# A change to a kernel

A Trainium2 kernel in raw Bass. Each change is traced through the code before it is run; then its result is given, and at the end why.

## The inputs

From the reference program:

~~~python
D_MODEL = 1024
BATCH = 1
SEQ = 256
DEPTH = 2
HEAD_DIM = 64
BLOCK = 128
LRU_WIDTH = D_MODEL // 2
LRU_BLOCKS = 8
LRU_BLOCK = LRU_WIDTH // LRU_BLOCKS
CONV_WIDTH = 4
LRU_C = 8.0
FOX_HEADS = (D_MODEL // 2) // HEAD_DIM
DIL_HEADS = (D_MODEL // 2) // HEAD_DIM
DIL_PATTERN = ((128, 1), (512, 4), (2048, 16))
SWA_Q_HEADS = (D_MODEL // 2) // HEAD_DIM
SWA_KV_HEADS = 2
SWA_WINDOW = 128
MEM_LEN = 256
XA_HEADS = 4
XA_HEAD_DIM = D_MODEL // XA_HEADS
D_FF = 4 * D_MODEL
ROPE_THETA = 10000.0
EPS = 1e-6
N_EVEN = (DEPTH + 1) // 2
N_ODD = DEPTH // 2
FOX_W = FOX_HEADS * HEAD_DIM
DIL_W = DIL_HEADS * HEAD_DIM
SWA_QW = SWA_Q_HEADS * HEAD_DIM
SWA_KW = SWA_KV_HEADS * HEAD_DIM
AB_IN = 2 * LRU_WIDTH + 3 * FOX_W + FOX_HEADS
AB_MIX = LRU_WIDTH + FOX_W
CD_IN = 3 * DIL_W + SWA_QW + 2 * SWA_KW
CD_MIX = DIL_W + SWA_QW
DEPTH_2 = 1
GRID_W = 64
N_Q_HEADS = 8
N_KV_HEADS = 2
ATTN_WIDTH = N_Q_HEADS * HEAD_DIM
KV_WIDTH = N_KV_HEADS * HEAD_DIM
Q_BLOCK = 128
DN_HEADS = 8
def setup_inputs(seed=0):
    out = dict(first_inputs(seed))
    for name, value in second_inputs(seed + 1).items():
        if name != "x":
            out[name + "_2"] = value
    return out
def setup_inputs(seed=0):
    import zlib
    import numpy as np
    out = dict(_drawn_inputs(seed))
    spreads = {}
    factors = {'lru_b_a': 8.0,
     'lru_b_i': 3.425,
     'cd_sink': 8.0,
     'xa_norm': 3.073,
     'b_ada_2': 5.005,
     'norm1_w_2': 3.358,
     'q_norm_w_2': 8.0,
     'k_norm_w_2': 8.0,
     'dn_norm_w_2': 7.719,
     'norm2_w_2': 3.332}
    for name, (base, spread) in spreads.items():
        noise = np.random.default_rng([zlib.crc32(name.encode()), seed]).standard_normal(out[name].shape)
        drawn = base * np.exp(spread * noise) if base else spread * noise
        out[name] = __import__('jax').numpy.asarray(drawn.astype(out[name].dtype))
    for name, factor in factors.items():
        out[name] = (out[name] * factor).astype(out[name].dtype)
    return out
~~~

## The kernel

This version passes the check below. Parts that the changes do not touch are left out, as marked.

~~~python
import itertools
import math
from contextlib import ExitStack
import numpy as np
import concourse.bass as bass
from concourse import mybir
F32 = mybir.dt.float32
ALU = mybir.AluOpType
ACT = mybir.ActivationFunctionType
AX = mybir.AxisListType
P = 128
S = 256
D = 1024
DC = D // P
# ... lines 15 to 17 left out
HD = 64
NE = 16
CAP = 2 * S // NE
EG = P // CAP
# ... lines 22 to 25 left out
UNIT = DC * 512
NB = 32
COLS = {}
NCOL = 0
# ... lines 30 to 38 left out
NCON = 0
# ... lines 40 to 47 left out
        at, n = CONS[name]
# ... lines 49 to 135 left out
def program(nc, a, out, plan):
    ctx = ExitStack()
    with ctx:
# ... lines 139 to 144 left out
        cols, cons, small_w = sb("cols", NCOL), sb("cons", NCON), sb("small_w", 64 + 256 + 128)
        arena, lru_w_, rtp = sb("arena", 13104), sb("lru_w", 1024), sb("root_pairs", 1024)
        more, rt, rs, sml = sb("more", 1280), sb("root", S), sb("rstd", S), sb("sml", 856)
        extra = sb("extra", UNIT)
        pb = ctx.enter_context(nc.psum_tensor("pb", [P, 8, 512], F32))
# ... lines 150 to 156 left out
        def col(name, i=0, n=1):
            at = COLS[name][0] + i
            return cols[:, at:at + n]
        def con(name, *shape):
            return view(cons, CONS[name][0], *(shape or (CONS[name][1],)))
        ident, ones, eps = con("ident"), con("ones"), con("eps")
        cum, neg = con("cum", 2, P), con("neg", 2, P)
        ehd = con("ehd", DC, 16)
        LATE, DEAD, LAST = CONS["rot1"][0], CONS["rot2"][0], NCON - UNIT // 2
        w_f, w_rt, w_ba = view(small_w, 0, DC, 8), view(small_w, 64, DC, NE), view(small_w, 192, DC, 32)
        xT, hT, memT = view(xTt, 0, DC, S), view(hTt, 0, DC, S), view(side, 0, DC, S)
# ... lines 168 to 176 left out
        fz = [arena[0:8, 1024 + S * i:1024 + S * (i + 1)] for i in range(4)]
# ... lines 178 to 229 left out
        beta, gl, gct, ekd = small(2, NE), small(2, NE), small(2, NE), small(2, NE)
# ... lines 231 to 288 left out
        small_in, late_in, lru_w_in = sem("small_loaded"), sem("constants_loaded"), sem("lru_w_loaded")
# ... lines 290 to 308 left out
        sp_abs, sp_exp, f_ready = sem("softplus_abs"), sem("softplus_exp"), sem("forget_cumulated")
# ... lines 310 to 353 left out
        HALF = (slice(0, 4), slice(4, 8))
        TOK = (slice(0, P), slice(P, S))
        FEAT = (slice(0, S), slice(S, 2 * S))
# ... lines 357 to 375 left out
        def block_of(layer, which):
            rows_ = kT if which == "k" else qT
            at_ = 4 * (which != "q0")
            return [rows_[:, at_ + 2 * f:at_ + 2 * f + 2, TOK[t]] for t in range(TT) for f in range(2)]
        ROTATED = [qT[:, 0:2, :], qT[:, 2:4, :], kT[:, 0:2, :], kT[:, 2:4, :], qT[:, 4:6, :], qT[:, 6:8, :], kT[:, 4:6, :]]
        def mixer_block(which):
            at_ = 4 if which == "kc" else 8
            return [zr[:, at_ + 2 * f:at_ + 2 * f + 2, TOK[t]] for t in range(TT) for f in range(2)]
# ... lines 384 to 392 left out
        pr3 = view(arena, 4096, 2, 2, S)
        def grouped(p, e):
            return (pr, pr3)[p % 2][:, e, :, :], (nmx, mxr)[p % 2][:, e, :], (den, es)[p % 2][:, e, :]
        PAIRS = [gq[:, 0:2, :], gq[:, 2:4, :], gk]
        QROOT, QINV = rtp[:, 512:768], rtp[:, 768:1024]
        decays = ring[:, ASLOT * UNIT + 3584:ASLOT * UNIT + 4096]
        def at_n(h):
# ... lines 400 to 405 stand in the diff
                eng.wait_ge(freed[b], use)
        def outs(stage):
            step = 1 if stage in WIDE else 2
            return [f"o{FIRST_HEAD[stage] + h}" for h in range(0, HEADS[stage], step)]
        def second(d):
            return 1 - d
        def first(item):
            return FIRST_HEAD[item[0]] + 2 * item[1]
        def half(h):
            return slice(HD * (h % 2), HD * (h % 2) + HD)
        @block.tensor
        def _(pe):
            at, bank, hs = [0], [0], [0]
            def fill(name, b=None):
                if b is None:
                    b = bank[0]
                    bank[0] = (b + 1) % 4
                if taken[b]:
                    pe.wait_ge(freed[b], taken[b])
                taken[b] += 1
                fillings[name] = (b, None, taken[b])
                return pb[:, b, :]
            def mark(ins, name, complete=True, u=None):
                b, _, use = fillings[name]
                marks[b] += 1
                ins.then_inc(filled[b], 1)
                if complete:
                    fillings[name] = (b, marks[b], use)
                if u is not None:
                    unit_read[u] = (b, marks[b])
# ... lines 436 to 447 left out
            def mm(o, l, r, st, sp):
                return nc.tensor.matmul(o, l, r, start=st, stop=sp)
# ... lines 450 to 453 left out
            def columns(tag, rhs, kc=DC, ready=None, middle=None, banks=(None, None), order=None):
                w, u = take()
                nt = w.shape[2] // P
                for b in range(0, nt, 2):
                    ps = fill(f"{tag}{b // 2}", banks[b // 2])
                    for j in range(2):
                        for i, k in enumerate(order or range(kc)):
                            if ready is not None and b == 0 and j == 0:
                                ready(i)
                            last = mm(ps[:, j * S:(j + 1) * S], w[:, k, (b + j) * P:(b + j + 1) * P],
                                      rhs(k) if callable(rhs) else rhs[:, k, :], i == 0, i == kc - 1)
                    mark(last, f"{tag}{b // 2}", u=u if b + 2 >= nt else None)
                    if b == 0 and middle is not None:
                        middle()
            def raw_columns(tag, norm_tag):
# ... lines 469 to 476 left out
                columns(tag, raw, ready=ready, middle=lambda: norm_of_sum(norm_tag),
# ... lines 478 to 553 left out
            def out_product(layer, i, x):
# ... lines 555 to 575 left out
                for f in range(2):
                    for k in range(4):
                        o = side_ * S + f * P
                        last = nc.tensor.matmul(pb[:, b, o:o + P], lhs[x][:, k, f * P:(f + 1) * P], rhs[x][:, k, :],
                                                start=x in "157" and f == 0 and k == 0, stop=x not in "15" and k == 3,
                                                skip_group_check=True)
                mark(last, name, True, u if x == "3" else None)
                product_done["out", layer, i, x] = (b, marks[b])
            def between_cross(layer, h, part):
                at_ = {(2, 1): (0, "1"), (3, 0): (0, "7"), (3, 1): (1, "1")}
# ... lines 586 to 589 left out
            def paired(items, ready, between, lead, values):
                def scores(item):
# ... lines 592 to 596 left out
                    for qb in range(2):
# ... lines 598 to 602 left out
                        if stage == "fox":
                            for e in range(2):
                                at_ = HD * e + 2 * p + e
                                pick = ident[half(e), at_:at_ + 1].broadcast_to([HD, P])
# ... lines 607 to 618 left out
                def weigh(item):
# ... lines 620 to 624 left out
                    at_ = [512 + HD * (p // 2) if stage == "swa" else HD * (2 * p + e) for e in range(2)]
# ... lines 626 to 727 left out
            def quad(q):
                return slice(CAP * q, CAP * q + CAP)
# ... lines 730 to 733 left out
            def gate_up(e, between=None):
# ... lines 735 to 737 left out
                for m in range(4):
# ... lines 739 to 747 left out
                    rows_ = CAP * (e % EG)
# ... lines 749 to 767 left out
            def down(e):
                copied(pe, f"ht{e}")
                ps = fill(f"dn{e}", 3)
                for m in range(2):
                    w, u = take()
                    for i in range(4):
                        f = 4 * m + i
                        if u == NDENSE + ONCE:
                            part = (w[0], w[1][:, 0:1024], w[1][:, 1024:2048], w[2])[i].rearrange("p (q n) -> p q n", q=4)
                        elif u != NDENSE + TWICE:
                            part = w[i // 2].rearrange("p (f q n) -> p f q n", f=2, q=4)[:, i % 2]
                        for q in range(4):
                            piece = w[4 * i + q] if u == NDENSE + TWICE else part[:, q, :]
                            last = mm(ps[quad(q), 0:S], hgT[:, f % 2, (f // 2) * CAP:(f // 2 + 1) * CAP], piece,
                                      f == 0, f == 7)
                    mark(last, f"dn{e}", m == 1, u)
            def combine(e):
                copied(pe, f"dn{e}", f"pg{e}")
                for q in range(4):
                    for c in range(2):
                        last = nc.tensor.matmul(pb[:, 4 + q, c * S:(c + 1) * S], yq[quad(q), c * P:(c + 1) * P],
                                                PGq[quad(q), :], start=False, stop=False, skip_group_check=True)
            def combine_half(c):
# ... lines 791 to 794 left out
                for q in range(4):
                    ins = nc.tensor.matmul(pb[:, 4 + q, c * S:(c + 1) * S], yq[quad(q), c * P:(c + 1) * P], PGq[quad(q), :],
                                           start=False, stop=True, skip_group_check=True)
                    mark(ins, f"sum{q}")
                    summed[q, c] = marks[4 + q]
            def down_by_features(e):
                copied(pe, f"ht{e}")
                for c in range(2):
                    w, u = take()
                    ps = fill(f"last{c}", 3 if c == 0 else 0)
                    for f in range(8):
                        if c == 1 and f % 2 == 0:
                            pe.wait_ge(last_part[f // 2], 16)
                        part = w[f // 4].rearrange("p (f q n) -> p f q n", f=4, q=4)[:, f % 4]
                        for q in range(4):
                            ins = mm(ps[quad(q), 0:P], hgT[:, f % 2, (f // 2) * CAP:(f // 2 + 1) * CAP], part[:, q, :],
# ... lines 811 to 815 left out
            def begin_sums(quarters):
                for q in quarters:
                    for c in range(2):
                        last = nc.tensor.matmul(pb[:, 4 + q, c * S:(c + 1) * S], ident, xT[:, 4 * c + q, :], start=c == 0, stop=False,
                                                skip_group_check=True)
                return last
            def gate_rows():
                ps = fill("gt2_rows", 3)
                for q in range(4):
                    for c in range(2):
                        last = mm(ps[quad(q), c * P:(c + 1) * P], modc[:, 40 + 4 * c + q:41 + 4 * c + q].broadcast_to([P, CAP]), ident,
                                  True, True)
                mark(last, "gt2_rows")
            def first_unit():
# ... lines 830 to 833 left out
                for k in range(DC):
# ... lines 835 to 840 left out
                    for b in range(2):
                        for j in range(2):
                            last = nc.tensor.matmul(ps[b][:, j * S:(j + 1) * S], w[:, k, (2 * b + j) * P:(2 * b + j + 1) * P], raw_x[:, k, :],
                                                    start=k == 0 and j == 0, stop=k == DC - 1, skip_group_check=True)
                        if k == DC - 1:
                            mark(last, f"ab_u{b}", u=u if b else None)
                    if k == 2:
                        norm_of_sum("ab")
            pe.wait_ge(filler_ready, 1)
            for i in range(20):
                nc.tensor.matmul(pb[:, 3, 0:P], epsm, epsm, start=True, stop=True)
            pe.wait_ge(small_in, 32)
# ... lines 853 to 864 stand in the diff
                pe.wait_ge(uc_ready, c + 1)
                ps = fill(f"lr{c}")
                for j in range(2):
                    last = mm(ps[:, j * S:(j + 1) * S], lru_w[:, 4 * j + c, :], uc[:, c, :], True, True)
                mark(last, f"lr{c}")
            columns("ab_q", hT)
            columns("ab_k", hT)
            w, u = take()
            rows("ab_v", hT, w, u, 0, 512)
# ... lines 874 to 877 left out
            norm_of_sum("mem", hT, 4)
            copied(pe, "o6")
            project(7, final=True)
            def cross_columns(layer, which, banks, middle=None):
                w, u = take()
                cross_unit[layer, which] = u
                m = [view(t, 0, 4, S) for t in (lru_w_, rtp)] if which == "k" else [hT[:, HALF[b_], :] for b_ in range(2)]
# ... lines 885 to 891 left out
                for x in "1567423":
# ... lines 893 to 904 left out
                    for f in range(2):
                        for k in range(4):
# ... lines 907 to 909 left out
                            last = nc.tensor.matmul(ps[b][:, o:o + P], lhs[x][:, k, f * P:(f + 1) * P], rhs[x][:, k, :],
                                                    start=x in "156" and f == 0 and k == 0, stop=x not in "15" and k == 3,
                                                    skip_group_check=True)
                    mark(last, name, True, u if x == "3" else None)
                    product_done["cross", layer, which, x] = (banks[b], marks[banks[b]])
                    if x == "6" and middle is not None:
                        middle()
            def cross(layer):
                columns(f"xk{layer}_0_", raw, ready=lambda k: pe.wait_ge(mn_ready, 9 * layer + k + 1), banks=(5, 6))
                norm_of_sum(f"xa{layer}")
                cross_columns(layer, "k", (4, 7, 5))
                for i in range(2):
# ... lines 922 to 925 left out
                    rows_ = {"11": lambda k: m[0][:, k, TOK[0]], "12": lambda k: m[1][:, k, TOK[0]], "22": lambda k: m[1][:, k, TOK[1]]}
                    rows_ |= {f"s{j + 1}": lambda k, j=j: vh[j][:, k, :] for j in range(4)}
# ... lines 928 to 930 left out
                    for n, (j, l, r, sums, weights) in enumerate((((0, 0), "11", "11", 0, 0), ((3, 1), "12", "21", 0, 0),
# ... lines 932 to 940 left out
                        for k in range(4):
                            last = nc.tensor.matmul(pv[j[0]][:, FEAT[j[1]]], rows_[l](k), cols_[r](k),
# ... lines 943 to 966 left out
            def up_columns(layer, i, ready):
# ... lines 968 to 977 left out
                for x in "1567423":
# ... lines 979 to 990 left out
                    for f in range(2):
                        for k in range(4):
# ... lines 993 to 995 left out
                            last = nc.tensor.matmul(ps[b][:, o:o + P], lhs[x][:, k, f * P:(f + 1) * P], rhs[x][:, k, :],
                                                    start=x in "156" and f == 0 and k == 0, stop=x not in "15" and k == 3,
                                                    skip_group_check=True)
                    mark(last, name, True, u if x == "3" else None)
                    product_done["up", layer, i, x] = (banks[b], marks[banks[b]])
            def mlp(layer):
# ... lines 1002 to 1007 left out
                for i in range(8):
# ... lines 1009 to 1012 left out
                    rows_ = {"11": lambda k: h[:, k, TOK[0]], "12": lambda k: h[:, 4 + k, TOK[0]], "22": lambda k: h[:, 4 + k, TOK[1]]}
# ... lines 1014 to 1021 left out
                    for n in order:
# ... lines 1023 to 1029 left out
                        for k in range(4):
                            last = nc.tensor.matmul(pq[j[0]][:, FEAT[j[1]]], rows_[l](k), cols_[r](k),
                                                    start=g == 0 and k == 0 and n < 4, stop=g == 3 and k == 3,
                                                    skip_group_check=True)
# ... lines 1034 to 1046 left out
            def mixer_columns(which, banks, middle=None):
# ... lines 1048 to 1056 left out
                for x in "1567423":
# ... lines 1058 to 1069 left out
                    for f in range(2):
                        for k in range(4):
# ... lines 1072 to 1074 left out
                            last = nc.tensor.matmul(ps[b][:, o:o + P], lhs[x][:, k, f * P:(f + 1) * P], rhs[x][:, k, :],
                                                    start=x in "156" and f == 0 and k == 0, stop=x not in "15" and k == 3,
                                                    skip_group_check=True)
# ... lines 1078 to 1081 left out
            def mixer_rows():
# ... lines 1083 to 1085 left out
                rows_ = {"11": hT[:, HALF[0], TOK[0]], "12": hT[:, HALF[1], TOK[0]], "22": hT[:, HALF[1], TOK[1]],
# ... lines 1087 to 1092 left out
                for n, (x, (b, side_), l, r, weights) in enumerate(products):
# ... lines 1094 to 1097 left out
                    for k in range(4):
                        last = nc.tensor.matmul(pv[b][:, FEAT[side_]], rows_[l][:, k, :], cols_[r][:, k, :],
                                                start=k == 0 and n < 4, stop=k == 3, skip_group_check=True)
# ... lines 1101 to 1116 left out
            paired(CD, {"dil": dil_ready, "swa": swa_ready}, between_cd, lambda: rows("cd_vd", hT, w, u, 2 * P, P),
# ... lines 1118 to 1144 left out
            for k in range(DC):
                ready(k)
                last = nc.tensor.matmul(ps[quad(k % 4), 0:S], w_ba[:, k, :], hT[:, k, :], start=k < 4, stop=k >= 4, skip_group_check=True)
            mark(last, "ba_parts")
            def beta_and_decay():
                copied(pe, "ba_parts")
                ps = fill("ba")
                for t in range(TT):
                    last = mm(ps[:, 32 * t:32 * t + 32], rt[:, TOK[t]], con("pile"), True, True)
                mark(last, "ba")
            columns("dq", hT, middle=beta_and_decay)
            piece = [None]
            def quarter(tag, w, c, u=None):
# ... lines 1158 to 1160 left out
                for k in range(DC):
                    last = mm(piece[0][:, j * S:(j + 1) * S], w[:, k, c * P:(c + 1) * P], hT[:, k, :], k == 0, k == DC - 1)
# ... lines 1163 to 1169 left out
            for t in range(TT):
                for d in range(2):
                    mm(ps[:, 16 * t + 8 * d:16 * t + 8 * d + 8], cum[:, d, :], gl[:, t, 8 * d:8 * d + 8], True, True)
                last = mm(ps[:, 32 + 16 * t:48 + 16 * t], ones, gl[:, t, :], True, True)
            mark(last, "gc")
            ps = fill("gcrow")
            for d in range(2):
# ... lines 1177 to 1183 stand in the diff
            def head_sums(tag, chunks, b=None):
                ps = fill(f"{tag}_sum", b)
                for c, sq_, count in sorted(chunks, key=lambda x: x[0] % 2):
                    r, j = divmod(c, 2)
                    pe.wait_ge(l2_sq, count)
                    last = nc.tensor.matmul(ps[quad(r), 0:S], ehd[:, j:j + 2, :].rearrange("p a b -> p (a b)"), sq_,
                                            start=j == 0, stop=j == 1, skip_group_check=True)
                mark(last, f"{tag}_sum")
            def head_spread(tag, order, inverse, count, banks):
                pe.wait_ge(inv_ready, count)
                ps = [fill(f"{tag}{r}", b) for r, b in zip(order, banks)]
                for j in range(2):
                    for i in range(2):
                        for n, r in enumerate(order):
                            pick = 32 * r + 2 * j + i
                            last = mm(ps[n][half(i), j * S:(j + 1) * S], ident[quad(r), pick:pick + 1].broadcast_to([32, HD]),
                                      inverse[quad(r), :], True, True)
                            if j == i == 1:
                                mark(last, f"{tag}{r}")
            def decay_rows(p, banks):
# ... lines 1204 to 1211 stand in the diff
                            mark(last, f"gr{2 * p + e}")
            def triangles(p, banks):
                ps = [fill(f"kk{2 * p + e}", banks[e]) for e in range(2)]
                for t in range(TT):
                    tok = slice(t * P, (t + 1) * P)
                    for at_, other in ((t, 4 + p), (2 + t, p)):
                        for e in range(2):
                            last = mm(ps[e][:, at_ * P:(at_ + 1) * P], cv[half(e), 4 + p, tok], cv[half(e), other, tok], True, True)
                            if at_ == 3:
# ... lines 1221 to 1240 left out
            rows("av", hT, w, u, 2 * P, P)
# ... lines 1242 to 1261 left out
            def one(b, rows_, at, n, l, r):
                return mm(pb[rows_, b, at:at + n], l, r, True, True)
# ... lines 1264 to 1401 left out
            columns("wo0_", sga, ready=lambda k: pe.wait_ge(mg_ready, k // 2 + 1))
# ... lines 1403 to 1444 left out
                last = nc.tensor.matmul(pb[:, 4, 16 * t:16 * t + 16], rs[:, TOK[t]], con("pile")[:, NE:2 * NE],
                                        start=False, stop=True, skip_group_check=True)
# ... lines 1447 to 1501 left out
        def full(eng, name):
            b, m, _ = fillings[name]
            eng.wait_ge(filled[b], m)
            return pb[:, b, :], freed[b]
# ... lines 1506 to 1510 left out
        def _(sp):
# ... lines 1512 to 1542 left out
            for u in order:
                w, nr, ncol = units[u]
                if u == 2:
                    sp.dma_start(lru_w_[:, :], a["lru_w"]).then_inc(lru_w_in, 16)
                    sp.dma_start(cons[:, EARLY:NCON], a["cons"][:, EARLY:NCON]).then_inc(late_in, 16)
# ... lines 1548 to 1613 left out
                if u == 0:
                    for i in range(4):
                        part = slice(i * UNIT // 4, (i + 1) * UNIT // 4)
                        sp.dma_start(t[:, at:at + UNIT][:, part], w[:, part]).then_inc(first_part[i] if i < 3 else loaded[slot_of[u]], 16)
                elif u < len(units) - 1:
                    sp.dma_start(t[:, at:at + n], w[:, 0:n]).then_inc(loaded[slot_of[u]], 16)
                else:
                    for i in range(4):
                        part = slice(i * UNIT // 4, (i + 1) * UNIT // 4)
                        sp.dma_start(t[:, at:at + UNIT][:, part], w[:, part]).then_inc(last_part[i], 16)
# ... lines 1624 to 1631 left out
            sp.dma_start(rows_out[:, 0:4, :], hT[:, 0:4, :]).then_inc(out_sent, 16)
            for i in range(2):
                sp.wait_ge(fin_dve, 3 + i)
                sp.wait_ge(fin_act, 3 + i)
                sp.dma_start(rows_out[:, 4 + 2 * i:6 + 2 * i, :], hT[:, 4 + 2 * i:6 + 2 * i, :]).then_inc(out_sent, 16)
            sp.wait_ge(out_sent, 48)
        @block.gpsimd
        def _(pool):
# ... lines 1640 to 1642 left out
            for c in range(DC):
                nc.gpsimd.tensor_scalar(raw(c), memT[:, c, :], col("mem_norm1", c), None, ALU.mult).then_inc(mn_ready, 1)
# ... lines 1645 to 1679 left out
        def _(act):
            def fn(o, i, f, **kw):
                return nc.scalar.activation(o, i, f, **kw)
# ... lines 1683 to 1687 left out
            def copy(name, dst, src=lambda ps: ps, scale=1.0):
                ps, free = full(act, name)
                fn(dst, src(ps), ACT.Copy, scale=scale).then_inc(free, 1)
# ... lines 1691 to 1697 left out
            def pair_squares(tag, gain=None):
                for i in range(4):
                    copied(act, f"{tag}{i // 2}_{i % 2}")
                    if gain is not None:
                        fn(raw(2 * i + 1), xT[:, 2 * i + 1, :], ACT.Copy, scale=gain(2 * i + 1)).then_inc(raw_act, 1)
                    fn(sq[:, 2 * i:2 * i + 2, :], xT[:, 2 * i:2 * i + 2, :], ACT.Square).then_inc(norm_sq, 2)
            def root(tag):
                ps, free = full(act, f"norm_{tag}")
                fn(rt[:, :], ps[:, 0:S], ACT.Sqrt, scale=1.0 / D, bias=eps).then_inc(free, 1)
# ... lines 1707 to 1709 left out
            def shift(at):
                for c in range(DC):
                    shifted[0] += 1
                    act.wait_ge(hs_ready, shifted[0])
                    fn(hT[:, c, :], hT[:, c, :], ACT.Identity, bias=modc[:, at + c:at + c + 1]).then_inc(h_ready, 1)
# ... lines 1715 to 1721 left out
            def paired(items, out_of, more_=None, first_=None):
                def exps(item):
                    stage, p = item
                    for e in range(2):
# ... lines 1726 to 1730 left out
                        if stage == "swa":
                            ins = fn(es[:, e, :], nmx[:, e, :], ACT.Exp, bias=col("sink", 2 * p + e))
                        ins.then_inc(p_ready, 1)
                def turned(item):
                    for e in range(2):
                        copy(f"t{first(item) + e}", pT[:, e, 0:384], lambda ps: ps[:, 0:384])
# ... lines 1737 to 1739 left out
                for i, item in enumerate(items):
# ... lines 1741 to 1743 left out
                    copy(f"early{first(item)}", out_of(i)[:, 0:P], lambda ps: ps[:, 384:512])
                    copy(f"o{first(item)}", out_of(i)[:, P:S], lambda ps: ps[:, 384:512])
                    if more_ is not None:
                        more_(i)
            def first_outs(layer):
                for i in range(2):
                    b, m = product_done["out", layer, i, "1"]
                    act.wait_ge(filled[b], m)
                    fn(out_p1[i], pb[:, b, 0:S], ACT.Copy).then_inc(op_copied, 1)
            def attention(stage, out_of, last_copy, first_outs_):
# ... lines 1754 to 1766 left out
                for h in range(heads):
                    if 0 < h < heads - 1:
                        exps(h + 1)
                    copy(f"t{h0 + h}", pT[:, (h0 + h) % 2, :])
                    if h == heads - 1:
                        first_outs_()
                    copy(f"o{h0 + h}", yT[:, 2 * h:2 * h + 2, :], pairs)
            def grouped_attention():
# ... lines 1775 to 1785 left out
                for p in range(4):
                    for e in range(2):
                        copy(f"t{h0 + 2 * p + e}", pT[:, e, :])
# ... lines 1789 to 1791 left out
                    copy(f"o{h0 + 2 * p}", gaT[:, p, :], lambda ps: ps[:, 0:S])
            act.dma_start(cons[:, 0:EARLY], a["cons"][:, 0:EARLY]).then_inc(small_in, 16)
            act.dma_start(cols[:, :], a["cols"]).then_inc(small_in, 16)
            act.dma_start(small_w[:, :], a["small_w"]).then_inc(small_w_in, 16)
            act.wait_ge(filler_ready, 1)
            fn(warm, epsm[:, 0:1], ACT.Sqrt)
            act.wait_ge(x_in, 16)
            squares(xT)
            act.wait_ge(small_in, 32)
            root("ab")
# ... lines 1802 to 1807 stand in the diff
                copy(f"ab_gate{i}", gt[:, 2 * i:2 * i + 2, :], pairs)
            act.wait_ge(hb_ready, 1)
            for c in range(4):
                ps, free = full(act, f"lr{c}")
                fn(l_r[:, c, :], ps[:, 0:S], ACT.Tanh, scale=0.5, bias=hba[:, c:c + 1])
                fn(l_i[:, c, :], ps[:, S:2 * S], ACT.Tanh, scale=0.5, bias=hbi[:, c:c + 1]).then_inc(free, 1)
            copy("ab_q0", qT[:, 0:2, :], pairs, 0.125)
# ... lines 1815 to 1819 left out
            copy("ab_q1", qT[:, 2:4, :], pairs, 0.125)
# ... lines 1821 to 1823 left out
            for i in range(2):
                copy(f"ab_k{i}", kT[:, 2 * i:2 * i + 2, :], pairs)
            for t in range(TT):
                copy(f"ab_v{t}", vt[:, t, 0:512])
            def mem_squares(i):
                if i in (1, 2):
                    act.wait_ge(mem_in, 16)
                    c = 4 * i - 4
                    fn(hT[:, c:c + 4, :], memT[:, c:c + 4, :], ACT.Square).then_inc(norm_sq, 4)
# ... lines 1833 to 1835 left out
            def first_block(layer, which):
                b, m = product_done["cross", layer, which, "1"]
                act.wait_ge(filled[b], m)
                fn(block_of(layer, which)[1], pairs(pb[:, b, :])[:, 0, :].rearrange("p (f t) -> p f t", f=2), ACT.Copy).then_inc(q1_copied, 1)
            def last_block(layer, which):
                b, _, use = fillings[f"x{which}{layer}_0"]
                act.wait_ge(out_ready, blocks_out_of(layer, which, 2))
                fn(block_of(layer, which)[0], pairs(pb[:, b, :])[:, 0, :].rearrange("p (f t) -> p f t", f=2), ACT.Copy).then_inc(freed[b], 1)
            def cross(layer, added):
# ... lines 1845 to 1847 left out
                for j in range(2):
                    copy(f"xk{layer}_0_{j}", kT[:, 2 * j:2 * j + 2, :], pairs)
# ... lines 1850 to 1852 left out
                for i in range(2):
                    b, m = product_done["value", layer, i, 0]
                    act.wait_ge(filled[b], m)
                    fn(vt[:, 0, 512 * i:512 * i + S], pb[:, b, 0:S], ACT.Copy).then_inc(vp_ready, 1)
# ... lines 1857 to 1860 left out
            def up_squares(layer, i):
# ... lines 1862 to 1878 left out
                fn(uz[0], pb[:, fills[0][0], FEAT[0]], ACT.Copy).then_inc(p1_copied, 1)
# ... lines 1880 to 1890 left out
            def mlp(layer):
# ... lines 1892 to 1898 left out
                for i in range(2):
# ... lines 1900 to 1904 left out
                    fn(quarters[0], ps[:, FEAT[0]], ACT.Copy).then_inc(q_copied, 1)
                    for c in FINISHED[4 * i:4 * i + 4]:
                        copied(act, f"dn{layer}_{c // 4}_{c % 4}")
                        if layer == 0:
                            fn(raw(c), xT[:, c, :], ACT.Copy, scale=col("cd_norm", c)).then_inc(raw_act, 1)
                            fn(sq[:, c, :], xT[:, c, :], ACT.Square).then_inc(norm_sq, 1)
                        else:
                            fn(sq[:, c, :], xT[:, c, :], ACT.Square)
                            fn(raw(c), xT[:, c, :], ACT.Square, scale=col("final_norm", c)).then_inc(norm_sq, 2)
# ... lines 1914 to 1916 left out
            def first_of_mixer(which, scale):
                b, m = product_done["mixer", which, "1"]
                act.wait_ge(filled[b], m)
                fn(mixer_block(which)[1], pb[:, b, FEAT[0]].rearrange("p (f t) -> p f t", f=2), ACT.Copy, scale=scale).then_inc(m1_copied, 1)
            def last_of_mixer(which, scale):
                b, _, use = fillings[f"cd_{which}0"]
                act.wait_ge(mout_ready, 2 * (MIXER.index(which) // 2) + 2)
                fn(mixer_block(which)[0], pb[:, b, FEAT[0]].rearrange("p (f t) -> p f t", f=2), ACT.Copy, scale=scale).then_inc(freed[b], 1)
            def swap_halves(r):
                for p in range(0, P, 32):
                    other = p + 32 if p % 64 == 0 else p - 32
                    z = zr[other:other + 32, 2 * r:2 * r + 2, :] if r < 6 else zk[other:other + 32]
                    fn(ROTATED[r][p:p + 32], z, ACT.Copy).then_inc(swapped, 1)
# ... lines 1930 to 1939 left out
            fn(vt[:, 0, FEAT[0]], pb[:, b, FEAT[0]], ACT.Copy).then_inc(mv_copied, 1)
# ... lines 1941 to 1943 left out
            for g in range(2):
                swap_halves(4 + g)
                copy(f"cd_kd{g}", zk[:, g, :], lambda ps: ps[:, 0:S])
            def copy_values():
                for t in range(TT):
                    copy(f"cd_vd{t}", vt[:, t, 512:640], lambda ps: ps[:, 0:P])
# ... lines 1950 to 1957 left out
            fn(rt[:, :], ps[:, 0:S], ACT.Sqrt, scale=1.0 / D, bias=eps2).then_inc(free, 1)
# ... lines 1959 to 1977 left out
            copy("ba_parts", rt[:, :], lambda ps: ps[:, 0:S])
# ... lines 1979 to 1981 left out
            act.wait_ge(sp_abs, 3)
            fn(sp_a[1], sp_a[0], ACT.Exp, scale=-1.0).then_inc(sp_exp, 1)
            fn(alog, col("a_log", 0, NE), ACT.Exp).then_inc(sp_exp, 1)
            copy("dq0", cp[:, 0:2, 2:2 + S], pairs)
            act.wait_ge(cvs_ready, 1)
            for r in range(2):
                head_squares(sqk[:, 2 * r:2 * r + 2, :], cv[:, 4 + 2 * r:6 + 2 * r, :])
# ... lines 1989 to 1997 stand in the diff
            for r in range(2):
                head_squares(sqk[:, 4 + 2 * r:6 + 2 * r, :], cv[:, 2 * r:2 * r + 2, :])
            head_root("l2", rt, 4, 0.25, 0)
            copy("dv1", cp[:, 10:12, 2:2 + S], pairs)
            def decay(h):
                r, c = half(h), h // 2
# ... lines 2004 to 2012 left out
            copy("aq0", gq[:, 0:2, :], pairs)
            decay(6)
            decay(7)
            copy("aq1", gq[:, 2:4, :], pairs)
# ... lines 2017 to 2019 left out
            for g in range(2):
                copy(f"ak{g}", gk[:, g, :], lambda ps: ps[:, 0:S])
# ... lines 2022 to 2026 left out
            for t in range(TT):
                copy(f"av{t}", gv[:, t, :], lambda ps: ps[:, 0:P])
            for r in range(3):
                copied(act, f"qn{r}")
                for p in range(0, P, 32):
                    other = p + 32 if p % 64 == 0 else p - 32
                    fn(swapped2[r][p:p + 32], PAIRS[r][other:other + 32], ACT.Copy).then_inc(swapped2_ready, 1)
# ... lines 2034 to 2043 left out
            for g in (0, 1):
                copy(f"X5_{g}", Xc[rows_of(g ^ 1), :, :], lambda ps: block_cols(ps[rows_of(g ^ 1), :]))
            for t in range(TT):
                copy(f"tok0{t}", ktok[:, t, :])
            for t in range(TT):
                copy(f"tok1{t}", vtok[:, t, :], scale=0.5)
            act.wait_ge(t64_zero, 1)
            copy("T5_1", T64[rows_of(1), :, 0:NB], lambda ps: block_cols(ps[rows_of(1), :]), -1.0)
            for g in (0, 1):
                copy(f"TT5_{g}", d_TT[rows_of(g ^ 1), 1 - g % 2, :, rows_of(g)], lambda ps: block_cols(ps[rows_of(g ^ 1), :]), -1.0)
            for e in range(2):
                copy(f"X6_{e}0", X6c[HD:P, 8 * e:8 * e + 8, :], lambda ps: ps[HD:P, :].rearrange("p (n x) -> p n x", n=8))
            for e in range(2):
                copy(f"TT6_{e}0", d_TT[0:HD, 0, 8 * e:8 * e + 8, HD:P],
# ... lines 2058 to 2060 left out
            for e in range(2):
                copy(f"st{e}", d_S[half(e), e, :, :], lambda ps: ps[half(e), :].rearrange("p (n x) -> p n x", n=8))
            for b in range(2):
                for e in range(2):
                    copy(f"do{e}{b}", d_o[half(e), 2 * b:2 * b + 2, :], lambda ps: pairs(ps[half(e), :]))
# ... lines 2066 to 2068 left out
            head_root("on", rt, 2, 1.0 / HD, 2)
# ... lines 2070 to 2104 left out
            for c in range(2):
                for q in (1, 3):
                    act.wait_ge(filled[4 + q], summed[q, c])
                    fn(hT[:, 4 * c + q, :], pb[:, 4 + q, c * S:(c + 1) * S], ACT.Copy).then_inc(fin_act, 1)
        @block.vector
        def _(dve):
# ... lines 2111 to 2229 left out
            for c in range(DC):
                V.tensor_scalar(raw_x[:, c, :], xT[:, c, :], col("ab_norm", c), None, ALU.mult).then_inc(raw_x_ready, 1)
            sum_pairs("ab")
            V.tensor_scalar(g16, cols[:, COLS["xa_norm0"][0]:COLS["xa_norm0"][0] + 16], 1.0 / 16, None, ALU.mult).then_inc(g16_ready, 1)
            link(V.tensor_scalar(sp_t[3], col("lam", 0, 4), -1.0, None, ALU.mult))
            V.scalar_tensor_tensor(sp_t[0], sp_t[3], -1.0, sp_t[3], ALU.mult, ALU.max).then_inc(sp_abs, 1)
            V.memset(eps2, EPS * EPS)
            V.memset(up[:, :, 0:3], 0.0).then_inc(pads, 1)
            V.tensor_scalar(hba, col("b_a", 0, 4), 0.5, None, ALU.mult)
            V.tensor_scalar(hbi, col("b_i", 0, 4), 0.5, None, ALU.mult).then_inc(hb_ready, 1)
            V.tensor_scalar(wq8, col("q_norm"), 0.125, None, ALU.mult)
            norm("ab", lambda c: col("ab_norm", c))
            dve.wait_ge(c_tanh, 1)
            link(V.scalar_tensor_tensor(csil, csil, 1.0, col("c", 0, 8), ALU.add, ALU.mult))
            V.tensor_scalar(csil, csil, 0.5, None, ALU.mult).then_inc(c_ready, 1)
            log1p(sp_t, 1, c4, sp_t[3])
            link(V.tensor_scalar(c4, c4, 4.0, None, ALU.mult))
            for i in range(2):
# ... lines 2248 to 2257 stand in the diff
                for j in range(1, 4):
                    ins = V.scalar_tensor_tensor(uc[:, c, :], up[:, c, j:j + S], col("conv_w", 4 * j + c), uc[:, c, :],
                                                 ALU.mult, ALU.add)
# ... lines 2261 to 2266 stand in the diff
            V.tensor_copy(cc[64:72, :], cc[0:8, :]).then_inc(f_ready, 1)
            dve.wait_ge(late_in, 16)
            for i in range(4):
                full(dve, f"lr{i}")
            copied(dve, "ab_gate0", "ab_gate1")
            link(V.tensor_tensor(l_g, gt, gt, ALU.mult))
# ... lines 2273 to 2290 left out
            def sum_memory():
                dve.wait_ge(norm_sq, 8 * NORMS.index("mem") + 8)
                link(V.tensor_tensor(hT[:, 0:4, :], hT[:, 0:4, :], hT[:, 4:8, :], ALU.add))
                link(V.tensor_tensor(hT[:, 0:2, :], hT[:, 0:2, :], hT[:, 2:4, :], ALU.add))
                V.tensor_tensor(hT[:, 0, :], hT[:, 0, :], hT[:, 1, :], ALU.add).then_inc(sum_ready, 1)
            paired(FOX, sum_memory)
            invert("mem")
            for c in range(DC):
                V.scalar_tensor_tensor(raw(c), memT[:, c, :], col("mem_norm0", c), rs[:, :], ALU.mult, ALU.mult).then_inc(mn_ready, 1)
# ... lines 2300 to 2844 left out
            for c in range(DC):
                V.scalar_tensor_tensor(hT[:, c, :], xT[:, c, :], gg[:, c:c + 1], rs[:, :], ALU.mult, ALU.mult).then_inc(hs_ready, 1)
# ... lines 2847 to 2878 left out
            V.scalar_tensor_tensor(sp_a[0], sp_a[3], -1.0, sp_a[3], ALU.mult, ALU.max).then_inc(sp_abs, 1)
# ... lines 2880 to 2937 left out
            for r in range(3):
                ps, free = full(dve, f"qn{r}")
                z = PAIRS[r]
                V.scalar_tensor_tensor(z, z, wq8 if r < 2 else col("k_norm"), pairs(ps), ALU.mult, ALU.mult).then_inc(free, 1)
# ... lines 2942 to 3033 left out
            for r in range(2):
                ps, free = full(dve, f"on{r}")
                o = d_o[:, 2 * r:2 * r + 2, :]
                V.scalar_tensor_tensor(o, o, col("dn_norm"), pairs(ps), ALU.mult, ALU.mult).then_inc(free, 1)
# ... lines 3038 to 3046 left out
            for i, name in enumerate(("wo0_0", "wo0_1", "wo1_0", "wo1_1", "wo1_2")):
# ... lines 3048 to 3054 left out
                for c in two:
                    V.tensor_scalar(hT[:, c, :], xT[:, c, :], g2s[:, c:c + 1], None, ALU.mult).then_inc(h_ready, 1)
# ... lines 3057 to 3123 left out
            for c in range(2):
                ps, free = full(dve, f"last{c}")
                V.tensor_tensor(yq[:, c * P:(c + 1) * P], ps[:, 0:P], rs[:, c * P:(c + 1) * P], ALU.mult).then_inc(free, 1)
                for q in (0, 2):
                    dve.wait_ge(filled[4 + q], summed[q, c])
                    V.tensor_copy(hT[:, 4 * c + q, :], pb[:, 4 + q, c * S:(c + 1) * S]).then_inc(fin_dve, 1)
def kernel(**inputs):
# ... lines 3131 to 3188 left out
    for u, (w, r0, nr, c0, ncol) in enumerate(units):
        part = w[r0:r0 + nr, c0:c0 + ncol].reshape(nr // P, P, ncol).transpose(1, 0, 2)
        if u == len(units) - 1:
            part = part.reshape(P, DC, 2, S).transpose(0, 2, 1, 3)
# ... lines 3193 to 3201 left out
~~~

## The check

Each version is built for the chip and then run in the instruction-level simulator with its race detector on. The run must end, and the outputs must be finite and agree with the reference within bounds. A version can fail by a data race, a semaphore race, a deadlock, NaN or inf, wrong values, a read of memory that it has not written, or a refusal by the build. The simulator fills memory that was never written with NaN and refuses most reads of bytes that still belong to an earlier tile.

## Change 1, to the kernel above

~~~diff
--- before.py
+++ after.py
@@ -400,6 +400,8 @@
             return 8 * (h % 2) + 2 * (h // 2)
         def rows_of(g, n=NB):
             return slice(n * g, n * g + n)
+        def decay_group(d, e):
+            return slice(HD * e + 32 * d, HD * e + 32 * d + NE)
         def copied(eng, *names):
             for name in names:
                 b, _, use = fillings[name]
@@ -853,12 +855,18 @@
             first_unit()
             ready = chunk_wait(h_ready)
             pe.wait_ge(small_w_in, 16)
-            ps = fill("ab_f")
+            ps = fill("ab_f_parts")
             for k in range(DC):
                 ready(k)
-                last = mm(ps[0:8, 0:S], w_f[:, k, :], hT[:, k, :], k == 0, k == DC - 1)
-            mark(last, "ab_f")
-            columns("ab_gate", hT)
+                last = nc.tensor.matmul(ps[quad(k % 4), 0:S], small_w[:, 8 * k:8 * k + 32], hT[:, k, :],
+                                        start=k < 4, stop=k >= 4, skip_group_check=True)
+            mark(last, "ab_f_parts")
+            def forget_rows():
+                pe.wait_ge(late_in, 16)
+                copied(pe, "ab_f_parts")
+                ps = fill("ab_f")
+                mark(mm(ps[0:8, 0:S], con("pile")[:, 0:8], rt[:, :], True, True), "ab_f")
+            columns("ab_gate", hT, middle=forget_rows)
             pe.wait_ge(lru_w_in, 16)
             pe.wait_ge(late_in, 16)
             for c in range(4):
@@ -1177,7 +1185,7 @@
                 for t in range(TT):
                     for e in range(2):
                         at_ = (2 * d + t) * P
-                        last = mm(ps[HD * e:HD * e + NE, at_:at_ + P], gl[:, t, :], cum[:, d, :], True, True)
+                        last = mm(ps[decay_group(d, e), at_:at_ + P], gl[:, t, :], cum[:, d, :], True, True)
             mark(last, "gcrow")
             quarter("dv", w, 2)
             quarter("dv", w, 3, u)
@@ -1204,8 +1212,8 @@
                 ps = [fill(f"gr{2 * p + e}", banks[e]) for e in range(2)]
                 for d in range(2):
                     for e in range(2):
-                        pick = HD * e + 8 * d + 2 * p + e
-                        rows_ = slice(HD * e, HD * e + NE)
+                        pick = HD * e + 32 * d + 8 * d + 2 * p + e
+                        rows_ = decay_group(d, e)
                         last = mm(ps[e][:, 2 * d * P:2 * (d + 1) * P], ident[rows_, pick:pick + 1].broadcast_to([NE, P]),
                                   decays[rows_, 2 * d * P:2 * (d + 1) * P], True, True)
                         if d:
@@ -1802,6 +1810,7 @@
             act.wait_ge(sp_abs, 1)
             fn(sp_t[1], sp_t[0], ACT.Exp, scale=-1.0).then_inc(sp_exp, 1)
             fn(csil, col("c", 0, 8), ACT.Tanh, scale=0.5).then_inc(c_tanh, 1)
+            copy("ab_f_parts", rt[:, :], lambda ps: ps[:, 0:S])
             act.wait_ge(sp_abs, 2)
             fn(fz[1], fz[0], ACT.Exp, scale=-1.0).then_inc(sp_exp, 1)
             for i in range(2):
@@ -1989,9 +1998,10 @@
             copy("dq1", cp[:, 2:4, 2:2 + S], pairs)
             copy("dv0", cp[:, 8:10, 2:2 + S], pairs)
             ps, free = full(act, "gcrow")
-            for e in range(2):
-                rows_ = slice(HD * e, HD * e + NE)
-                ins = fn(decays[rows_, :], ps[rows_, :], ACT.Copy)
+            for d in range(2):
+                for e in range(2):
+                    part = slice(2 * d * P, 2 * (d + 1) * P)
+                    ins = fn(decays[decay_group(d, e), part], ps[decay_group(d, e), part], ACT.Copy)
             ins.then_inc(free, 1)
             silu_tanh(1)
             act.wait_ge(cvs_ready, 2)
@@ -2248,10 +2258,6 @@
                 ps, free = full(dve, f"ab_u{i}")
                 dve.wait_ge(pads, 1)
                 V.tensor_tensor(up[:, 2 * i:2 * i + 2, 3:3 + S], pairs(ps), by_rstd(2), ALU.mult).then_inc(free, 1)
-            ps, free = full(dve, "ab_f")
-            V.tensor_scalar(fz[3], ps[0:8, 0:S], col("fox_b")[0:8, :], -1.0, ALU.add, ALU.mult).then_inc(free, 1)
-            copied(dve, "ab_f")
-            V.scalar_tensor_tensor(fz[0], fz[3], -1.0, fz[3], ALU.mult, ALU.max).then_inc(sp_abs, 1)
             for c in range(4):
                 copied(dve, f"ab_u{c // 2}")
                 link(V.tensor_scalar(uc[:, c, :], up[:, c, 0:S], col("conv_w", c), col("conv_b", c), ALU.mult, ALU.add))
@@ -2261,6 +2267,10 @@
                     if j < 3:
                         link(ins)
                 ins.then_inc(uc_ready, 1)
+            ps, free = full(dve, "ab_f")
+            V.tensor_scalar(fz[3], ps[0:8, 0:S], col("fox_b")[0:8, :], -1.0, ALU.add, ALU.mult).then_inc(free, 1)
+            copied(dve, "ab_f")
+            V.scalar_tensor_tensor(fz[0], fz[3], -1.0, fz[3], ALU.mult, ALU.max).then_inc(sp_abs, 1)
             log1p(fz, 2, fy[0], fz[3])
             link(V.memset(cc, 0.0))
             link(V.tensor_tensor_scan(cc[0:8, :], fy[0], fy[0], 0.0, ALU.add, ALU.max))
~~~

### Trace

1. Hunks in order.
- New helper `decay_group(d, e)`: partitions 64e+32d to 64e+32d+16.
- PE: `ab_f` becomes `ab_f_parts` (8 matmuls into four quadrants of one bank) plus `ab_f` inside `forget_rows`. The latter reads `con("pile")[:, 0:8]` and `rt`, and runs as `middle` of `ab_gate`. One more fill results.
- PE `gcrow`: output partitions go from 64e to 64e+32d.
- PE `decay_rows`: `pick` and `rows_` move with d.
- ACT: a new copy of `ab_f_parts` to `rt`.
- ACT `gcrow`: four copies instead of two, into `decays`.
- DVE: the `ab_f` block moves from before the `uc` loop to after it.

2. Parts matmul. `small_w[:, 8*k:8*k+32]` at k=0 is columns 0:32, at k=3 24:56, at k=7 56:88. The tensor has 448 columns, filled by one DMA, and `pe.wait_ge(small_w_in, 16)` stands in front. The first 8 columns equal `w_f[:, k, :]`. The other 24 are later blocks' weights or `w_rt`, all loaded and finite. Quadrants run 0,1,2,3,0,1,2,3, with `start=k < 4`. Each first matmul clears only its own bank × quadrant, so k=4..7 add onto k=0..3. All 128 rows of columns 0:256 are written before ACT copies `ps[:, 0:S]`.

3. Does the pile give the right sum? `ba` uses `con("pile")` against a 32-column output over identically built parts, and the router takes its columns 16:32. Both uses agree with a one at p % 32 == j. With that, columns 0:8 sum rows j, 32+j, 64+j, 96+j, which are the eight chunks of head j; unwanted rows meet zeros. The constant's values are left out. Shapes: lhsT [128, 8], rhs [128, 256], out [8, 256]. These are legal.

4. Who else touches `rt`? `root("ab")` writes it on ACT, and the DVE inversion reads it before `norm("ab", ...)` raises `h_ready`. The parts matmuls wait for all h chunks, and `full(act, "ab_f_parts")` waits for their completion, so the overwrite follows that read. PE reads `rt` after `copied(pe, "ab_f_parts")`, whose increment sits on the copy itself. `root("mem")` overwrites it after `norm_mem`, which PE issues later. TensorE matmuls complete in program order, so its fill count covers the read.

5. Is `late_in` a cycle? PE now waits inside unit 1. SP issues the constants at `if u == 2:`, as the first printed action of that trip and before unit 2's load. Waiting there does not require unit 1 to have been released, on the printed lines.

6. Does the moved DVE block deadlock? DVE frees `ab_u0` and `ab_u1`, runs four `uc` trips (uc_ready 1..4), then handles `ab_f`. The `uc` trips wait for `ab_u` only. PE reaches `ab_f` after ACT's parts copy, and ACT needs only `sp_abs` 1 and the fill for that. ACT then waits `sp_abs` 2 and copies the gates. With a rotation such as u0:0, u1:1, norm:2, parts:3, gate0:0, ab_f:1, gate1:2, lr0:3, lr1:0, the fill of lr1 waits for gate0's copy. That waits for `sp_abs` 2, and so for DVE after the `uc` loop. No arrow leads back. `first_unit`'s fills are partly left out; the argument needs only four-deep rotation.

7. Neighbours on DVE. The removed wait `copied(dve, "ab_f")` moves along with its reader of `fz[3]`. `log1p(fz, 2, ...)` still follows ACT's second `sp_exp`. In the old order `fz[3]` already lived across the `uc` loop, so `uc` does not share its bytes. The extra fill turns all later rotating banks by one. `fill` still waits `freed[b]`, but interplay with explicitly numbered banks 0..3 is partly in omitted lines.

8. `gcrow`. For d=0, t=0,1, columns 0:256 go to partitions 0:16 and 64:80. For d=1, columns 256:512 go to 32:48 and 96:112. K is 128, so these differ in column tile, not row tile. ACT copies `part` 0:256 from the d=0 groups and 256:512 from the d=1 groups, exactly what was written. ACT is strict FIFO and the free increment rides on the last copy. The readers' wait for that copy is not printed.

9. `decay_rows`, indices. For p=0: (d,e)=(0,0) pick 0, rows 0:16; (0,1) pick 65, rows 64:80; (1,0) pick 40, rows 32:48; (1,1) pick 105, rows 96:112. For p=3, (1,1): 64+32+8+6+1=111, inside 96:112. Values are right, and all start partitions are multiples of 32.

10. `decay_rows`, banks. Operands with K=16 occupy one 32-row tile, chosen by their start partition. Issue order is row tile 0 into `ps[0][:, 0:256]`, row tile 64 into `ps[1][:, 0:256]`, row tile 32 into `ps[0][:, 256:512]`, row tile 96 into `ps[1][:, 256:512]`. Before the change `rows_` was 64e for both d, so each bank saw one row tile. Now bank `ps[0]` receives tiles 0 and 32, and `ps[1]` tiles 64 and 96, each writing all 128 partitions, i.e. the same quadrants.

11. Does anything separate them? Between the first and third matmul there is only the e=1 matmul, in another row tile. No wait stands inside the loops, and `mark` comes only at `if d:`. The Trainium skill's TensorE page says matmuls in distinct row groups run concurrently, starting about 4 ns apart. With 256 columns each, the first is still streaming when the third starts. Completion in program order does not prevent overlap. The Trainium skill's PSUM page says two TensorE writes from different row tiles of one tiling mode into one bank × quadrant raise `PSUM_COLLISION`, from 4 fp32 columns up. Here there are 256.

12. Comparison with other tiled loops. `head_spread` keeps bank n with quadrant r, `combine` keeps bank 4+q with `quad(q)`, and `triangles` keeps `ps[e]` with `half(e)`. These do not put two row tiles in one bank; the changed loop does.

13. Weighing. The forget-gate rewrite closes on waits and values, apart from the unseen bank interplay. The lasting fault is in `decay_rows`: two unordered writes to one PSUM bank from different row tiles, on every call, with finite and correct values otherwise. The forecast is a PSUM bank conflict, uncertain only in whether the detector models concurrency between row tiles.

Verdict before the run: it fails with a data race (chance of passing: 40 in 100).

### Result

The version failed with a data race.

~~~text
PsumBankConflict: PSUM bank conflict (core 0): PE WRITE(pb) and the earlier PE WRITE(pb) both use PSUM bank 6, partitions 0-31, and nothing orders them: the earlier instruction is PE instruction #3015 and engine PE is only synchronized with PE instructions through #2998. PSUM collision: two Tensor Engine matmuls from different row tiles (stationary operands at SBUF partitions 0 and 32, tiling mode 32x128) write the same PSUM bank quadrant (partitions 0-127 and 0-127) without ordering. The PE array runs different row tiles of one tiling mode concurrently; on trn2 this is NRT error 1004 (PSUM_COLLISION) at 4 or more fp32 columns per matmul and silently wrong sums at 1-2 columns.
Prior Instruction I-4023 :  PE Matmult wait:S[bank_freed7]>=43 out=[dt.float32@pb_set+3072:[[4096, 128], [1, 256]]] in=[dt.float32@ring_set+15872:[[24576, 16], [1, 256]], dt.float32@cons_set+129:[[3777, 16], [0, 128]]] start_tensor_calc=True stop_tensor_calc=True tile_size=(32, 128) tile_position=(0, 0) 
Current Instruction I-4025 :  PE Matmult out=[dt.float32@pb_set+3328:[[4096, 128], [1, 256]]] in=[dt.float32@ring_set+802560:[[24576, 16], [1, 256]], dt.float32@cons_set+121033:[[3777, 16], [0, 128]]] start_tensor_calc=True stop_tensor_calc=True tile_size=(32, 128) tile_position=(32, 0)  update:S[bank_filled6]++1
~~~

## Trying a fix

Steps 10 and 11 found it: I-4023 (row tile 0) and I-4025 (row tile 32) are `decay_rows` at d=0 and d=1 in `ps[0]`, bank 6, partitions 0-127. Both directions of one e must share a row tile; the `decays` copy can gather them, so `gcrow` keeps its four groups.

~~~diff
--- before.py
+++ after.py
@@ -1213,6 +1213,6 @@
                 for d in range(2):
                     for e in range(2):
-                        pick = HD * e + 32 * d + 8 * d + 2 * p + e
-                        rows_ = decay_group(d, e)
+                        pick = HD * e + 8 * d + 2 * p + e
+                        rows_ = decay_group(0, e)
                         last = mm(ps[e][:, 2 * d * P:2 * (d + 1) * P], ident[rows_, pick:pick + 1].broadcast_to([NE, P]),
                                   decays[rows_, 2 * d * P:2 * (d + 1) * P], True, True)
@@ -2002,5 +2002,5 @@
                 for e in range(2):
                     part = slice(2 * d * P, 2 * (d + 1) * P)
-                    ins = fn(decays[decay_group(d, e), part], ps[decay_group(d, e), part], ACT.Copy)
+                    ins = fn(decays[decay_group(0, e), part], ps[decay_group(d, e), part], ACT.Copy)
             ins.then_inc(free, 1)
             silu_tanh(1)
~~~

Each bank of `decay_rows` now sees one row tile, 0 or 64, as in the passing kernel. The copies fill rows 0:16 and 64:80 with both column halves, moving d=1 down 32 partitions as `swap_halves` also does. No count or space changes. What remains is a second fault hidden after the stop, such as the extra `ab_f` fill turning later banks or an unprinted reader of `rt`. Chance of passing: 86 in 100.

The patched version failed with a data race.

~~~text
PsumBankConflict: PSUM bank conflict (core 0): DVE READ(pb) and the earlier PE WRITE(pb) both use PSUM bank 0, partitions 0-31, and nothing orders them: the earlier instruction is PE instruction #3943 and engine DVE is only synchronized with PE instructions through #3940. Two engines may not access one 2048-byte PSUM bank within the same 32-partition quadrant at the same time, reads included and whether or not their bytes overlap (here partitions 0-127 on PE and 0-127 on DVE): the bank is one single-ported RAM per partition and the hardware does not arbitrate. On trn2 the NEFF runs to completion and NRT reports TRAINIUM_NC_ERROR_TYPE_PSUM_COLLISION (NRT_EXEC_COMPLETED_WITH_ERR, code 1004), a colliding read can return corrupted data and a colliding Activation or DVE write is mostly dropped; measured for every pairing of a PE write, an Activation read or write and a DVE read or write in one block, clean across quadrants and across banks. Order the two with a semaphore wait, or put them on different banks. (neuron-cc's scheduler fences such pairs, in a pass concourse does not run; Tile 
~~~

### A second try, on top of the first

The first fault is gone: the message has moved from PE #3015 to #3943, and another that it hid shows. DVE, ordered only through PE #3940, reads bank 0 while #3943 writes it, and the message is cut at "Tile". No changed line stands at such a late PE instruction, but one acts on it: `fill("ab_f")` in `forget_rows` is a second call without a bank where one stood, so `bank[0]` advances once more and every later rotating bank turns by one. Step 7 left its interplay with explicitly numbered banks open; likely left-out lines reach #3943 that way. A repair has to restore the rotation. Placing `ab_f` in the bank of `ab_f_parts`, already copied out by then, does so without touching either sum or any later stage.

~~~diff
--- before.py
+++ after.py
@@ -865,5 +865,5 @@
                 pe.wait_ge(late_in, 16)
                 copied(pe, "ab_f_parts")
-                ps = fill("ab_f")
+                ps = fill("ab_f", fillings["ab_f_parts"][0])
                 mark(mm(ps[0:8, 0:S], con("pile")[:, 0:8], rt[:, :], True, True), "ab_f")
             columns("ab_gate", hT, middle=forget_rows)
~~~

An explicit bank leaves `bank[0]` alone, so `ab_gate1` and all later rotating fills get the banks of the passing kernel. The fill waits for ACT's copy through `freed`, and both counts of that bank grow in order. The next rotating use, likely `lr1`, waits for DVE's read of `ab_f`, which follows the four `uc` trips and depends on no later fill. The risk is that the late conflict, whose lines are unprinted, has another origin. Chance of passing: 85 in 100.

The patched version passed the check.

The first try's run confirms the row-tile cause, and the last confirms that `ab_f`'s extra rotating fill set off the bank 0 conflict; the route to it rests on left-out lines and was guessed. The patch cures both faults in the simulator; the patched version was not run on a chip. It gives up the four row tiles of `decay_rows`. "Both directions of one e must share a row tile" is too strong: a wait between them would also do. "A repair has to restore the rotation" is too strong as well: the message itself names a semaphore wait between the read and the write, or other banks for the two. "No changed line stands at such a late PE instruction" was not shown, since the calls of `decay_rows` are left out.

## Why change 1 failed

The rule that decides the first fault is on the PSUM page of the Trainium skill: two matmuls from different row tiles of one tiling mode may not write one bank × quadrant unordered. Before the change, `slice(HD * e, HD * e + NE)` gave both directions the same row tile, so each bank saw only one. A chip would be harmed too: the page measured error 1004 at 4 or more fp32 columns, and each matmul here has 256.

The second fault falls under the wider rule of the same page: no two engines may access one bank × quadrant at once, reads included, so a wait must order them. Before the change the rotation gave the banks out so that this pair did not conflict. One more `fill` without a bank turned all later ones. Restoring the rotation removed the conflict. The lines that pair the read with the write are left out, so whether a wait is missing there, and was spared only by the old rotation, stays open.

The trace in hindsight. The forecast of a PSUM bank conflict was right, and steps 10 and 11 decided it. The first run also settles step 13's doubt whether the checker models row-tile concurrency. Step 7 saw that the extra fill turns the later banks and left their interplay with explicit banks open; the first try's run shows that the turned rotation was a second fault, so step 13's "lasting fault is in `decay_rows`" was incomplete. One detail is false, without effect: step 5 calls the constants' load the first printed action at `if u == 2:`, but the `lru_w` load is printed before it. Step 8's reading, that `gcrow` differs only in column tile, is consistent with the patched version, which keeps those output groups. The pass of the patched version also bears out step 3's pile values and step 4's order on `rt`. Step 6's sample rotation, with `ab_f` in a bank of its own, no longer describes it.

To carry over. When a change moves a small-K matmul's operands to other start partitions, list the row tile of every matmul that writes each PSUM bank. Two different row tiles of one tiling mode in one bank × quadrant need a wait or an explicit drain between them, even at disjoint columns. When a change adds a fill to a rotation of banks, check every later stage that relies on which bank it gets, or place the new fill so that the rotation stays as it was.
